# A change to a kernel

A Trainium2 kernel in raw Bass for eight cores. Each change is traced through the code before it is run; then its result is given, and at the end why.

## The inputs

From the reference program:

~~~python
D_MODEL = 1024
BATCH = 4
SEQ = 8192
DEPTH = 1
DEC_BATCH = 32
DEC_SEQ = 64
PAST_LEN = 1024
CHUNK = 64
D_POOL = D_MODEL // 2
POOL_WINDOWS = (2, 4, 8, 16)
N_POOL_GROUPS = 4
POOL_GROUP = D_POOL // N_POOL_GROUPS
POOL_STATE = 15
D_SGU = D_MODEL // 2
N_SGU_GROUPS = 4
SGU_GROUP = D_SGU // N_SGU_GROUPS
SGU_CHUNK = 128
D_IN = 2 * D_POOL + 3 * D_SGU + 2 * D_MODEL
EPS = 1e-6
kernel_name = "pool_sgu_gated_stream_encoder"
def setup_inputs(seed: int = 0) -> dict:
    key = jax.random.key(seed)
    ks = jax.random.split(key, 16)
    f32 = jnp.float32
    def nrm(k, shape, scale):
        return scale * jax.random.normal(k, shape, f32)
    return {
        "x_prompt": nrm(ks[0], (BATCH, SEQ, D_MODEL), 1.0),
        "x_sample": nrm(ks[1], (DEC_BATCH, DEC_SEQ, D_MODEL), 1.0),
        "cache_pool": nrm(ks[2], (DEPTH, DEC_BATCH, POOL_STATE, D_POOL), 1.0),
        "norm_g": 1.0 + nrm(ks[3], (DEPTH, D_MODEL), 0.05),
        "w_in": nrm(ks[4], (DEPTH, D_MODEL, D_IN), D_MODEL ** -0.5),
        "w_pool": nrm(ks[5], (DEPTH, N_POOL_GROUPS, POOL_GROUP, POOL_GROUP), POOL_GROUP ** -0.5),
        "pool_scale": 1.0 + nrm(ks[6], (DEPTH, D_POOL), 0.1),
        "ln_g": 1.0 + nrm(ks[7], (DEPTH, D_SGU), 0.05),
        "ln_b": nrm(ks[8], (DEPTH, D_SGU), 0.02),
        "w_s": nrm(ks[9], (DEPTH, N_SGU_GROUPS, SGU_CHUNK, SGU_CHUNK), SGU_CHUNK ** -0.5),
        "b_s": 1.0 + nrm(ks[10], (DEPTH, N_SGU_GROUPS, SGU_CHUNK), 0.1),
        "w_a": nrm(ks[11], (DEPTH, D_POOL, D_MODEL), D_POOL ** -0.5),
        "w_b": nrm(ks[12], (DEPTH, D_SGU, D_MODEL), D_SGU ** -0.5),
        "w_o": nrm(ks[13], (DEPTH, D_MODEL, D_MODEL), D_MODEL ** -0.5),
        "final_g": 1.0 + nrm(ks[14], (D_MODEL,), 0.05),
    }
~~~

## The kernel

This version passes the check below. Parts that the changes do not touch are left out, as marked.

~~~python
import numpy as np
from contextlib import ExitStack
import concourse.bass as bass
import concourse.mybir as mybir
from concourse.bass_utils import run_bass_kernel_spmd
F32 = mybir.dt.float32
BF16 = mybir.dt.bfloat16
ALU = mybir.AluOpType
AF = mybir.ActivationFunctionType
P = 128
D = 1024
DIN = 4608
DP = 512
TP = 512
TS = 256
H = 16
EPS = 1e-6
WINDOWS = (2, 4, 8, 16)
NPS = 8
NTMP = 10
NX = 5
C_A, C_GA, C_U, C_V, C_GB, C_RA, C_RB = 0, 512, 1024, 1536, 2048, 2560, 3584
class _Op:
    __slots__ = ("eng", "emit", "deps", "token", "is_dma", "name", "needed")
class Sched:
    ENGS = ("pe", "act", "dve", "pool", "sp")
    def __init__(self, nc, stack):
# ... lines 28 to 31 left out
        self.eng_sem = {e: stack.enter_context(nc.semaphore("prog_" + e)) for e in ("pe", "act", "dve", "pool")}
# ... lines 33 to 35 left out
    def _dma_sem(self, name):
        if name not in self.dma_sems:
            self.dma_sems[name] = self.stack.enter_context(self.nc.semaphore("dma_" + name))
            self.dma_cnt[name] = 0
        return self.dma_sems[name]
    def add(self, eng, emit, reads=(), writes=(), dma=None, name=""):
        op = _Op()
        op.eng, op.emit, op.name = eng, emit, name
        op.is_dma = dma is not None
        op.needed = False
        op.token = None
        deps = []
        for k in reads:
            w = self.last_writer.get(k)
            if w is not None:
                deps.append((w, "raw"))
        for k in writes:
            w = self.last_writer.get(k)
            if w is not None:
                deps.append((w, "waw"))
            for r in self.readers.get(k, ()):
                deps.append((r, "war"))
        for k in reads:
            self.readers.setdefault(k, []).append(op)
        for k in writes:
            self.last_writer[k] = op
            self.readers[k] = []
        final = []
        seen = set()
        for d, kind in deps:
            if d is op or id(d) in seen:
                continue
            if (not op.is_dma) and (not d.is_dma) and d.eng == eng == "pe":
                continue
            seen.add(id(d))
            final.append(d)
            d.needed = True
        op.deps = final
        if op.is_dma:
            sem = self._dma_sem(dma)
            self.dma_cnt[dma] += 16
            op.token = (sem, self.dma_cnt[dma])
        self.ops[eng].append(op)
        return op
# ... lines 80 to 101 left out
class Tile:
    def __init__(self, sample, row0, first, last_prompt):
        self.sample = sample
        self.row0 = row0
        self.first = first
        self.last_prompt = last_prompt
        self.T = TS if sample else TP
        self.ns = self.T // P
        self.n32 = []
def build_program(NT):
    nc = bass.Bass("TRN2", target_bir_lowering=False)
    def din(name, shape):
        return nc.dram_tensor(name, list(shape), F32, kind="ExternalInput").ap()
    def dout(name, shape):
        return nc.dram_tensor(name, list(shape), F32, kind="ExternalOutput").ap()
    xp_d = din("xp", [NT * TP, D])
    xh_d = din("xh", [H, D])
    xs_d = din("xs", [TS, D])
    cp_d = din("cp", [60, DP])
    cols_d = din("vecs", [P, 13])
    ident_d = din("ident", [P, P])
    ng_d = din("norm_g", [1, D])
    win_d = din("w_in", [18, P, 2048])
    wpool_d = din("w_pool", [4, P, P])
    lng_d = din("ln_g", [1, DP])
    lnb_d = din("ln_b", [1, DP])
    wst_d = din("w_s", [P, 4, P])
    bs_d = din("b_s", [1, DP])
    wa_d = din("w_a", [4, P, 1024])
    wb_d = din("w_b", [4, P, 1024])
    wo_d = din("w_o", [2, P, 4096])
    fg_d = din("final_g", [1, D])
    yp_d = dout("yp", [NT * TP, D])
    ys_d = dout("ys", [TS, D])
    spp_d = dout("spp", [15, DP])
    sps_d = dout("sps", [60, DP])
# ... lines 138 to 140 left out
    NTT = len(tiles)
    with ExitStack() as st:
        def sb(name, shape, dt):
            return st.enter_context(nc.sbuf_tensor(name, list(shape), dt))
        Win = sb("Win", [P, 18, 8, 256], BF16)
        Wa = sb("Wa", [P, 4, 4, 256], BF16)
        Wb = sb("Wb", [P, 4, 4, 256], BF16)
        Wof = sb("Wo", [P, 4096], F32)
        Wo = Wof[:, :].bitcast(BF16).rearrange("p (h k n) -> p h k n", h=2, k=8)
        Wp = sb("Wp", [P, 4, P], BF16)
        WTp = sb("WTp", [P, 4, P], BF16)
        WTs = sb("WTs", [P, 4, P], BF16)
        g_row = sb("g_row", [P, D], F32)
        fg_row = sb("fg_row", [P, D], F32)
        B2 = sb("B2", [P, 4, P], F32)
        identf = sb("identf", [P, P], F32)
        identb = sb("identb", [P, P], BF16)
        ones = sb("ones", [P, P], F32)
        cols = sb("cols", [P, 16], F32)
        row0 = sb("row0", [1, DP], F32)
        invc = sb("invc", [P, 4, H], F32)
        tmpc = sb("tmpc", [P, H], F32)
        carry = sb("carry", [P, 4, H], F32)
        tails = sb("tails", [P, 4, 64], F32)
        stats = sb("stats", [P, 256], F32)
        xr = [sb("xr%d" % i, [P, D], F32) for i in range(NX)]
        xn = [sb("xn%d" % i, [P, D], BF16) for i in range(2)]
        junk = sb("junk", [P, D], BF16)
        hTf = [sb("hT%d" % i, [P, 8 * TP], BF16) for i in range(2)]
        hTh = sb("hTh", [P, 8, H], BF16)
        tmp = [sb("tmp%d" % i, [P, H + TP], F32) for i in range(NTMP)]
        pa = [sb("pa%d" % i, [P, TP], BF16) for i in range(2)]
        fa = sb("fa", [P, 4, TP], BF16)
        n_buf = sb("n_buf", [P, 4 * DP], BF16)
        s_bf = sb("s_bf", [P, 4, TP], BF16)
        mgf = sb("mg", [P, 2048], F32)
        mg = mgf[:, :].bitcast(BF16).rearrange("p (a b) -> p a b", a=8)
        kx = {}
        ps = [st.enter_context(nc.psum_tensor("ps%d" % i, [P, 512], F32)) for i in range(NPS)]
        S = Sched(nc, st)
        v_ = lambda ap, a: ap.rearrange("p (a b) -> p a b", a=a)
        for ti, t in enumerate(tiles):
            t.b = b = ti % 2
            if t.sample:
                assert b == 1
                t.hT = v_(hTf[1][:, 0:8 * TS], 8)
# ... lines 187 to 205 left out
        kmg = [("mg", j) for j in range(8)]
        def mg_scratch(i):
            return mgf[:, i * 512:(i + 1) * 512], kmg[2 * i:2 * i + 2]
# ... lines 209 to 214 left out
        def take(kind, n):
            k = ctr[kind] % n
            ctr[kind] += 1
            return k
        def stat(n=1):
            slot = take("stat", 32)
            return stats[:, slot * 8:slot * 8 + n], ("stat", slot)
        def next_ps():
            k = take("ps", NPS)
            return ps[k], ("ps", k)
        def next_tmp():
            k = take("tmp", NTMP)
            return tmp[k], ("tmp", k)
        def dma(eng, out, in_, reads, writes, sem, name=""):
            if sem[0] in "cw":
                ctr["uniq"] += 1
                sem = "%s_%d" % (sem, ctr["uniq"])
            return S.add(eng, lambda e, o=out, i=in_: e.dma_start(out=o, in_=i), reads=reads, writes=writes,
                         dma=sem, name=name)
        out_ops = []
        def load_x_sub(t, s, after=()):
            k = take("x", NX)
            kx.setdefault(k, (xr[k], ("x", k)))
            src = (xs_d if t.sample else xp_d)[t.row0 + s * P:t.row0 + (s + 1) * P, :]
            dma("sp", xr[k][:, :], src, list(after), [("x", k)], "x%d" % k, "loadx")
            return k
        def load_block(W, src, key, i, after=()):
            sizes = W.shape[2] * W.shape[3]
            dma("pool", W[:, i, :, :].rearrange("p k n -> p (k n)"), src[i, :, 0:sizes], [],
                [(key, i)] + list(after), "w", key)
        def load_win(c0):
            load_block(Win, win_d, "Win", c0 // 256)
        def win_w(kc, c0):
            return Win[:, c0 // 256, kc, c0 % 256:c0 % 256 + P]
        def quarter(W, kc, j):
            return W[:, j // 2, kc, (j % 2) * P:(j % 2) * P + P]
        def rsqrt_chain(src, pre_scale, rd, nparts=P):
            tt, ktt = stat()
            rs, krs = stat()
            S.add("pool", lambda e: e.tensor_scalar(out=tt[0:nparts, :], in0=src, scalar1=pre_scale, scalar2=EPS,
                                                    op0=ALU.mult, op1=ALU.add), rd, [ktt])
            S.add("pool", lambda e: e.tensor_tensor(out=rs[0:nparts, :], in0=tt[0:nparts, :],
                                                    in1=neghalf[0:nparts, :], op=ALU.pow),
                  [ktt, "neghalf"], [krs])
            return rs, krs
        def prep_square(k, nparts=P):
            ss, kss = stat()
            buf, kb = kx[k]
            S.add("act", lambda e: e.activation(out=junk[0:nparts, :], in_=buf[0:nparts, :], func=AF.Square,
                                                accum_out=ss[0:nparts, :]), [kb], [kss, "junk"])
            rs, krs = rsqrt_chain(ss[0:nparts, :], 1.0 / D, [kss], nparts)
            return k, rs, krs, nparts
        def prep_scale(pk):
            k, rs, krs, nparts = pk
            buf, kb = kx[k]
            xi = take("xn", 2)
            S.add("dve", lambda e: e.scalar_tensor_tensor(
                out=xn[xi][0:nparts, :], in0=buf[0:nparts, :], scalar=rs[0:nparts, :],
                in1=g_row[0:nparts, :], op0=ALU.mult, op1=ALU.mult), [kb, krs, "g_row"], [("xn", xi)])
            return xi
        def bfview(bank):
            return bank[:, :].bitcast(BF16).rearrange("p (k t) -> p k t", k=8)
        def transpose_pe(xi, dst, kdst, n=P):
            bank, bk = next_ps()
            ptv = bfview(bank)
            def tr(e):
                ins = None
                for kc in range(8):
                    ins = e.transpose(out=ptv[:, kc, 0:n], in_=xn[xi][0:n, kc * P:(kc + 1) * P],
                                      identity=identb[0:n, 0:n])
                return ins
            S.add("pe", tr, [("xn", xi), "identb"], [bk])
            return lambda: S.add("act", lambda e: e.activation(out=dst, in_=ptv[:, :, 0:n], func=AF.Copy), [bk],
                                 [kdst])
        def transpose_dma(xi, t, s):
            extra = k_shared if tiles.index(t) == 3 else []
            S.add("sp", lambda e: e.dma_start_transpose(out=t.hT[:, :, s * P:(s + 1) * P], in_=xn[xi][:, :]),
                  reads=[("xn", xi)], writes=[t.khT[s]] + [k for k in extra if k != t.khT[s]],
                  dma="tr%d%d" % (t.b, s), name="xpose")
        def group(cols_n, mms, rk):
            bank, bk = next_ps()
            n = len(mms)
            def mm(e):
                ins = None
                for i, (l, r) in enumerate(mms):
                    ins = e.matmul(out=bank[:, 0:cols_n], lhsT=l, rhs=r, start=(i == 0), stop=(i == n - 1))
                return ins
            S.add("pe", mm, rk, [bk])
            return bank, bk
        def win_group(t, c0):
            return group(t.T, [(win_w(kc, c0), t.hT[:, kc, :]) for kc in range(8)],
                         [("Win", c0 // 256)] + t.khT)
        def v_mm(t, s):
            return group(512, [(t.hT[:, kc, s * P:(s + 1) * P], Win[:, C_V // 256:C_V // 256 + 2, kc, :])
                               for kc in range(8)],
                         [("Win", C_V // 256), ("Win", C_V // 256 + 1), t.khT[s]])
        def v_half(t, s, h, bank, bk):
            i = C_V // 256 + h
            def mm(e):
                ins = None
                for kc in range(8):
                    ins = e.matmul(out=bank[:, h * 256:(h + 1) * 256], lhsT=t.hT[:, kc, s * P:(s + 1) * P],
                                   rhs=Win[:, i, kc, :], start=(kc == 0), stop=(kc == 7))
                return ins
            S.add("pe", mm, [("Win", i), t.khT[s]], [bk])
        def v_norm(t, s, bank, bk):
            st6, k6 = stat(6)
            mv, kmv = stat(2)
            nmr, knm = stat()
            S.add("dve", lambda e: e.bn_stats(out=st6, in_=bank[:, :]), [bk], [k6])
            S.add("dve", lambda e: e.bn_aggr(out=mv, in_=st6), [k6], [kmv])
            rstd, krs = rsqrt_chain(mv[:, 1:2], 1.0, [kmv])
            S.add("pool", lambda e: e.tensor_scalar(out=nmr, in0=mv[:, 0:1], scalar1=rstd, scalar2=-1.0,
                                                    op0=ALU.mult, op1=ALU.mult), [kmv, krs], [knm])
            S.add("act", lambda e: e.activation(out=t.n[:, s, :], in_=bank[:, :], func=AF.Identity,
                                                scale=rstd, bias=nmr), [bk, krs, knm], [t.kn[s]])
            if t.sample:
                n32, kn32 = Wof[:, s * DP:(s + 1) * DP], ("wo_n", s)
                S.add("act", lambda e: e.activation(out=n32, in_=bank[:, :], func=AF.Identity,
                                                    scale=rstd, bias=nmr), [bk, krs, knm, "wo_x"], [kn32])
                t.n32.append((s, n32, kn32))
        lnr = Wof[:, 2048:3072]
        def v_rows_out(t):
            for s, n32, kn32 in t.n32:
                S.add("pool", lambda e, n32=n32: e.tensor_tensor(out=n32, in0=n32, in1=lnr[:, 0:DP],
                                                                 op=ALU.mult), [kn32, "wo_g"], [kn32])
                S.add("pool", lambda e, n32=n32: e.tensor_tensor(out=n32, in0=n32, in1=lnr[:, DP:2 * DP],
                                                                 op=ALU.add), [kn32, "wo_b"], [kn32])
                out_ops.append(dma("sp", sv_d[s * P:(s + 1) * P, :], n32, [kn32], [], "sv%d" % s))
        def tv(buf, lo, hi, sample):
            if sample:
                return buf[:, 0:320].rearrange("p (s l) -> p s l", s=4)[:, :, lo:hi]
            return buf[:, lo:hi]
        def a_group(t, g):
            sl, ksl = next_tmp()
            L = 80 if t.sample else H + TP
# ... lines 351 to 365 left out
            for i in range(g + 1):
# ... lines 367 to 369 left out
                S.add("dve", lambda e, dst=dst, src=src, lo=lo, k=k: e.tensor_tensor(
                    out=tv(dst, lo, L, t.sample), in0=tv(src, lo, L, t.sample), in1=tv(src, lo - k, L - k, t.sample),
                    op=ALU.add), [ksrc], [kdst])
                src, ksrc = dst, kdst
            pi = take("pa", 2)
            pav = pa[pi][:, 0:t.T]
            outv = pav.rearrange("p (s l) -> p s l", s=4) if t.sample else pav
            S.add("dve", lambda e: e.scalar_tensor_tensor(
                out=outv, in0=tv(src, H, L, t.sample), scalar=1.0 / w, in1=tv(sl, H, L, t.sample),
                op0=ALU.mult, op1=ALU.subtract), [ksrc, ksl], [("pa", pi)])
            if t.first:
                S.add("dve", lambda e: e.tensor_tensor(out=tmpc[:, :], in0=src[:, H:2 * H], in1=invc[:, g, :],
                                                       op=ALU.mult), [ksrc, "invc"], ["tmpc"])
                S.add("dve", lambda e: e.tensor_tensor(out=pav[:, 0:H], in0=tmpc[:, :], in1=sl[:, H:2 * H],
                                                       op=ALU.subtract), ["tmpc", ksl], [("pa", pi)])
            if t.sample:
                S.add("dve", lambda e: e.tensor_copy(out=tg, in_=tv(sl, L - H, L, True)), [ksl], [("tails", g)])
            else:
                S.add("dve", lambda e: e.tensor_copy(out=carry[:, g, :], in_=sl[:, TP:TP + H]), [ksl],
                      [("carry", g)])
            return g, pi, sg, ksg
        def a_finish(t, ag):
            g, pi, sg, ksg = ag
            bank, bk = group(t.T, [(Wp[:, g, :], pa[pi][:, 0:t.T])], ["Wp", ("pa", pi)])
            S.add("dve", lambda e: e.scalar_tensor_tensor(
                out=t.fa[:, g, :], in0=bank[:, 0:t.T], scalar=psc_col(g), in1=sg[:, 0:t.T],
                op0=ALU.mult, op1=ALU.mult), [bk, "cols", ksg], [t.kfa[g]])
        def gb_group(t, g):
            bank, bk = win_group(t, C_GB + g * P)
            sg, ksg = next_tmp()
            S.add("act", lambda e: e.activation(out=sg[:, 0:t.T], in_=bank[:, 0:t.T], func=AF.Silu), [bk], [ksg])
            bank2, bk2 = win_group(t, C_U + g * P)
            S.add("dve", lambda e: e.tensor_tensor(out=sg[:, 0:t.T], in0=bank2[:, 0:t.T], in1=sg[:, 0:t.T],
                                                   op=ALU.mult), [bk2, ksg], [ksg])
            return g, sg, ksg
        def z_group(t, gg):
            g, sg, ksg = gg
            bank, bk = next_ps()
            WT = WTs if t.sample else WTp
            def mm(e):
                ins = None
                for s in range(t.ns):
                    ins = e.matmul(out=bank[:, s * P:(s + 1) * P], lhsT=t.n[:, s, g * P:(g + 1) * P],
                                   rhs=WT[:, g, :], start=True, stop=True)
                return ins
            S.add("pe", mm, ["WTs" if t.sample else "WTp"] + t.kn, [bk])
            z, kz = next_tmp()
            if t.sample:
                zv = z[:, 0:TS].rearrange("p (s i) -> p s i", s=4)
                bv = bank[:, 0:TS].rearrange("p (s i) -> p s i", s=4)
                b2 = B2[:, g:g + 1, 0:64].broadcast_to([P, 4, 64])
            else:
                zv = z[:, 0:TP].rearrange("p (s i) -> p s i", s=4)
                bv = bank[:, :].rearrange("p (s i) -> p s i", s=4)
                b2 = B2[:, g:g + 1, :].broadcast_to([P, 4, P])
            S.add("dve", lambda e: e.scalar_tensor_tensor(out=zv, in0=bv, scalar=lng_col(g), in1=b2,
                                                          op0=ALU.mult, op1=ALU.add),
                  [bk, "cols", "B2"], [kz])
            S.add("dve", lambda e: e.tensor_tensor(out=t.s[:, g, :], in0=z[:, 0:t.T], in1=sg[:, 0:t.T],
                                                   op=ALU.mult), [kz, ksg], [t.ks[g]])
        def merge_block(t, j, mid=()):
            T = t.T
            ba, ka = win_group(t, C_RA + j * P)
            sa, ksa = next_tmp()
            S.add("act", lambda e: e.activation(out=sa[:, 0:T], in_=ba[:, 0:T], func=AF.Sigmoid), [ka], [ksa])
            bb, kb = win_group(t, C_RB + j * P)
            sbt, ksb = next_tmp()
            S.add("act", lambda e: e.activation(out=sbt[:, 0:T], in_=bb[:, 0:T], func=AF.Sigmoid), [kb], [ksb])
            for x in mid:
                a_finish(*x)
            ya, kya = group(T, [(quarter(Wa, kc, j), t.fa[:, kc, :]) for kc in range(4)],
                            [("Wa", j // 2)] + t.kfa)
            S.add("dve", lambda e: e.tensor_tensor(out=sa[:, 0:T], in0=ya[:, 0:T], in1=sa[:, 0:T], op=ALU.mult),
                  [kya, ksa], [ksa])
            yb, kyb = group(T, [(quarter(Wb, kc, j), t.s[:, kc, :]) for kc in range(4)],
                            [("Wb", j // 2)] + t.ks)
            S.add("dve", lambda e: e.tensor_tensor(out=sbt[:, 0:T], in0=yb[:, 0:T], in1=sbt[:, 0:T], op=ALU.mult),
                  [kyb, ksb], [ksb])
            S.add("dve", lambda e: e.tensor_tensor(out=t.mg[:, j, :], in0=sa[:, 0:T], in1=sbt[:, 0:T], op=ALU.add),
                  [ksa, ksb], [t.kmg[j]])
# ... lines 450 to 471 left out
        def out_finish(t, o):
# ... lines 473 to 477 left out
            out_ops.append(dma("sp", dst, xr[xk][:, :], [("x", xk)], [], "y%d" % xk, "store"))
        def stage_O(t, xks, last, then=None):
            pend = None
            for s in range(t.ns):
# ... lines 482 to 487 left out
            out_finish(t, pend)
        def state_rows(src, kread, n, outs):
            bank, bk = next_ps()
            def tr(e):
                ins = None
                for g in range(4):
                    ins = e.transpose(out=bank[0:n, g * P:(g + 1) * P], in_=src[:, g, :], identity=identf[:, :])
                return ins
            S.add("pe", tr, kread + ["identf"], [bk])
            sl, ksl = next_tmp()
            S.add("act", lambda e: e.activation(out=sl[0:n, 0:512], in_=bank[0:n, :], func=AF.Copy), [bk], [ksl])
            for i, (r0, dst) in enumerate(outs):
                out_ops.append(dma("sp", dst, sl[r0:r0 + 15, 0:512], [ksl], [], "st%d_%d" % (n, i), "state"))
        cpt = Wof[0:64, 3072:3584]
        def load_tails():
            S.add("dve", lambda e: e.memset(cpt, 0.0), [], ["wo_c"])
            for sg in range(4):
                dma("sp", cpt[sg * H + 1:(sg + 1) * H, :], cp_d[sg * 15:(sg + 1) * 15, :], ["wo_c"],
                    [("cpt", sg)], "c", "cp")
        def spread_tails():
            bank, bk = next_ps()
            def tr(e):
                ins = None
                for g in range(4):
                    ins = e.transpose(out=bank[:, g * 64:(g + 1) * 64], in_=cpt[:, g * P:(g + 1) * P],
                                      identity=identf[0:64, 0:64])
                return ins
            S.add("pe", tr, ["wo_c", "identf"] + [("cpt", sg) for sg in range(4)], [bk])
            S.add("act", lambda e: e.activation(out=tails[:, :, :], in_=bank[:, 0:256].rearrange(
                "p (g l) -> p g l", g=4), func=AF.Copy), [bk], [("tails", g) for g in range(4)])
        WT32, kW32 = mg_scratch(0)
        WS32, kS32 = mg_scratch(1)
        v4 = lambda ap: ap.rearrange("p (g i) -> p g i", g=4)
        WT32v, WS32v = v4(WT32), v4(WS32)
        def load_spatial(eng):
            dma(eng, WT32v[0:64, :, :], wst_d[0:64, :, :], kW32, ["WT0"], "c")
            dma(eng, WT32v[64:128, :, 64:128], wst_d[64:128, :, 64:128], kW32, ["WT1"], "c")
        def load_spatial_s(eng):
            dma(eng, WS32v[0:64, :, 0:64], wst_d[0:64, :, 0:64], kS32, ["WS0"], "c")
            dma(eng, WS32v[64:128, :, 64:128], wst_d[0:64, :, 0:64], kS32, ["WS1"], "c")
        def spread_bs():
            bank, bk = next_ps()
            S.add("pe", lambda e: e.matmul(out=bank[:, :], lhsT=ones[0:1, :], rhs=row0[0:1, :],
                                           start=True, stop=True), ["row0", "ones"], [bk])
            S.add("dve", lambda e: e.tensor_copy(out=B2.rearrange("p g i -> p (g i)"), in_=bank[:, :]), [bk], ["B2"])
        def setup_spatial():
            S.add("act", lambda e: e.activation(out=WTp.rearrange("p g i -> p (g i)"), in_=WT32, func=AF.Copy),
                  kW32 + ["WT0", "WT1"], ["WTp"])
            S.add("act", lambda e: e.activation(out=WTs.rearrange("p g i -> p (g i)"), in_=WS32, func=AF.Copy),
                  kS32 + ["WS0", "WS1"], ["WTs"])
            bank2, bk2 = next_ps()
            S.add("pe", lambda e: e.matmul(out=bank2[:, :], lhsT=ones[:, :], rhs=WT32, start=True, stop=True),
                  kW32 + ["WT0", "WT1", "ones"], [bk2])
            for g in range(4):
                S.add("dve", lambda e, g=g: e.scalar_tensor_tensor(
                    out=B2[:, g, :], in0=bank2[:, g * P:(g + 1) * P], scalar=lnb_col(g), in1=B2[:, g, :],
                    op0=ALU.mult, op1=ALU.add), [bk2, "cols", "B2"], ["B2"])
        def invc_steps():
            S.add("dve", lambda e: e.memset(invc[:, :, :], 0.0), [], ["invc"])
            for g, w in enumerate(WINDOWS):
                for i in range(w - 1):
                    S.add("dve", lambda e, g=g, i=i, w=w: e.memset(invc[:, g, i:i + 1], 1.0 / (i + 1) - 1.0 / w),
                          [], ["invc"])
        def make_invc():
            for g, w in enumerate(WINDOWS):
                S.add("dve", lambda e, g=g, w=w: e.tensor_scalar(
                    out=invc[:, g, :], in0=invc[:, g, :], scalar1=first_col, scalar2=1.0 / w,
                    op0=ALU.mult, op1=ALU.add), ["cols"], ["invc"])
        t0, t1 = tiles[0], tiles[1]
        dma("act", g_row[:, :], ng_d.partition_broadcast(P), [], ["g_row"], "c")
        x0 = [load_x_sub(t0, 0)]
        load_win(C_V)
        load_win(C_V + 256)
        dma("act", identf[:, :], ident_d[:, :], [], ["identf"], "c")
        dma("act", row0[:, :], bs_d[:, :], [], ["row0"], "c")
        dma("act", cols[:, 0:13], cols_d[:, :], [], ["cols"], "c")
        S.add("dve", lambda e: e.memset(ones[:, :], 1.0), [], ["ones"])
        S.add("dve", lambda e: e.memset(neghalf, -0.5), [], ["neghalf"])
        warm, kwarm = stat()
        S.add("act", lambda e: e.activation(out=warm, in_=ones[:, 0:1], func=AF.Square), ["ones"], [kwarm])
        S.add("dve", lambda e: e.memset(WT32v[64:128, :, 0:64], 0.0), [], kW32)
        S.add("dve", lambda e: e.memset(WS32, 0.0), [], kS32)
        load_spatial("act")
        x0 += [load_x_sub(t0, s) for s in range(1, 4)]
        xsk = [load_x_sub(t1, 0)]
        kx["s1"] = (Wof[:, 0:1024], "wo_x")
        kx["h"] = (Wof[:, 1024:2048], "wo_h")
        dma("sp", kx["h"][0][0:H, :], xh_d[:, :], [], ["wo_h"], "c", "loadxh")
        dma("sp", kx["s1"][0], xs_d[P:2 * P, :], [], ["wo_x"], "c", "loadx")
        load_spatial_s("sp")
        load_tails()
        dma("sp", lnr[:, 0:DP], lng_d.partition_broadcast(P), [], ["wo_g"], "c")
        dma("sp", lnr[:, DP:2 * DP], lnb_d.partition_broadcast(P), [], ["wo_b"], "c")
        order = [C_GB, C_U, C_GB + 256, C_U + 256, C_A, C_GA, "Wp", C_A + 256, C_GA + 256]
        for i in range(4):
            order += [C_RA + i * 256, C_RB + i * 256, ("Wa", i), ("Wb", i)]
        kwo = [["wo_x", "wo_h", ("wo_n", 0), ("wo_n", 1)], ["wo_g", "wo_b", "wo_c"] + [("cpt", i) for i in range(4)]]
        def load_weights(n):
            for _ in range(min(n, len(order))):
                w = order.pop(0)
                if w == "Wp":
                    dma("pool", Wp[:, :, :], wpool_d.rearrange("g c d -> c g d"), [], ["Wp"], "w", "wp")
                elif isinstance(w, int):
                    load_win(w)
                else:
                    load_block({"Wa": Wa, "Wb": Wb}[w[0]], {"Wa": wa_d, "Wb": wb_d}[w[0]], *w)
        invc_steps()
        make_invc()
        S.add("dve", lambda e: e.tensor_copy(out=identb[:, :], in_=identf[:, :]), ["identf"], ["identb"])
        spread_bs()
        subs = [(t0, s) for s in range(4)] + [(t1, s) for s in range(2)]
        xk = x0 + xsk + ["s1"]
        vb = {}
        def start_scale(i):
            pk = prep_square(xk[i])
            load_weights(1)
            return prep_scale(pk)
        def start_xpose(i, xi):
            t, s = subs[i]
            return transpose_pe(xi, t.hT[:, :, s * P:(s + 1) * P], t.khT[s])
        def start_v(i, h=None):
            if i not in vb:
                vb[i] = next_ps()
            for hh in range(2) if h is None else (h,):
                v_half(*subs[i], hh, *vb[i])
        def start_norm(i):
            v_norm(*subs[i], *vb[i])
        c = start_xpose(0, start_scale(0))
        xi = start_scale(1)
        c()
        start_v(0, 0)
        c = start_xpose(1, xi)
        xi = start_scale(2)
        c()
        start_v(1, 0)
        c = start_xpose(2, xi)
        xi = start_scale(3)
        c()
        start_v(2, 0)
        for i in range(3):
            start_v(i, 1)
        c = start_xpose(3, xi)
        xi = start_scale(4)
        c()
        start_norm(0)
        start_v(3)
        c = start_xpose(4, xi)
        xih = prep_scale(prep_square("h", H))
        xi = start_scale(5)
        c()
        start_norm(1)
        load_weights(1)
        ch = transpose_pe(xih, hTh[:, :, :], "hTh", H)
        start_v(4)
        c = start_xpose(5, xi)
        ch()
        c()
        start_norm(2)
        load_weights(1)
        start_v(5)
        start_norm(3)
        load_weights(1)
        setup_spatial()
        spread_tails()
        start_norm(4)
        start_norm(5)
        load_weights(len(order))
        v_rows_out(t1)
        for h in range(2):
            load_block(Wo, wo_d, "Wo", h, kwo[h])
        def carry_in(g):
            bankh, bkh = group(H, [(win_w(kc, C_A + g * P), hTh[:, kc, :]) for kc in range(8)],
                               [("Win", g // 2), "hTh"])
            S.add("act", lambda e: e.activation(out=carry[:, g, :], in_=bankh[:, 0:H], func=AF.Copy), [bkh],
                  [("carry", g)])
        def stage_A(ts):
            pend = []
            for g in range(4):
                for t in ts:
                    if t.first:
                        carry_in(g)
                    if len(pend) == 2:
                        a_finish(*pend.pop(0))
                    ag = a_group(t, g)
                    if len(ts) == 1 and pend:
                        a_finish(*pend.pop(0))
                    pend.append((t, ag))
            return pend
        def stage_B(ts, pend):
            gbs = []
            for g in range(4):
                for t in ts:
                    gg = gb_group(t, g)
                    if pend:
                        a_finish(*pend.pop(0))
                    if len(gbs) == len(ts):
                        z_group(*gbs.pop(0))
                    gbs.append((t, gg))
            for x in gbs:
                z_group(*x)
        def stage_M(t, nxt, nx, mid=()):
            pks = []
            def scale_next():
                if pks:
                    s, pk = pks.pop(0)
                    transpose_dma(prep_scale(pk), nxt, s)
            for j in range(8):
                merge_block(t, j, mid if j == 0 else ())
                scale_next()
                if nx is not None and j < nxt.ns:
                    pks.append((j, prep_square(nx[j])))
            while pks:
                scale_next()
        def load_next(t, after=()):
            return [load_x_sub(t, s, after) for s in range(t.ns)]
        stage_B([t0, t1], [])
        pend = stage_A([t0, t1])
        state_rows(tails, [("tails", g) for g in range(4)], 64,
                   [(sg * H + 1, sps_d[sg * 15:(sg + 1) * 15, :]) for sg in range(4)])
        nx = load_next(tiles[2], [("Wb", 3)])
        dma("sp", fg_row[:, :], fg_d.partition_broadcast(P), [], ["fg_row"], "c")
        stage_M(t0, None, None, pend)
        stage_M(t1, tiles[2], nx)
        res0 = load_next(t0)
        res1 = [load_x_sub(t1, 0)]
        stage_O(t0, res0, False, lambda: res1.append(load_x_sub(t1, 1)))
        stage_O(t1, res1, False)
        prev = None
        for ti in range(2, NTT):
            t = tiles[ti]
            nxt = tiles[ti + 1] if ti + 1 < NTT else None
            for s in range(t.ns):
                v_norm(t, s, *v_mm(t, s))
            if prev is not None:
                stage_O(prev[0], prev[1], False)
            pend = stage_A([t])
# ... lines 724 to 738 left out
            def _(eng):
                S.emit_engine("sp", eng)
            @block.tensor
            def _(eng):
                S.emit_engine("pe", eng)
            @block.scalar
            def _(eng):
                S.emit_engine("act", eng)
            @block.vector
            def _(eng):
                S.emit_engine("dve", eng)
            @block.gpsimd
            def _(eng):
                S.emit_engine("pool", eng)
    return nc
_PROG_CACHE = {}
def kernel(x_prompt, x_sample, cache_pool, norm_g, w_in, w_pool, pool_scale, ln_g, ln_b, w_s, b_s,
# ... lines 756 to 758 left out
    B, SEQ, _ = x_prompt.shape
    DB, DS, _ = x_sample.shape
    n_cores = 8
    assert B * 2 == n_cores and DB == 4 * n_cores and DS == 64
    half = SEQ // 2
    NT = half // TP
    assert NT * TP == half
    if NT not in _PROG_CACHE:
        _PROG_CACHE[NT] = build_program(NT)
    nc = _PROG_CACHE[NT]
    def blocks(w, kc, nb, width):
        w = f(w).reshape(kc, P, nb, width)
        return np.ascontiguousarray(w.transpose(2, 1, 0, 3)).reshape(nb, P, kc * width)
    shared = {
        "ident": np.eye(P, dtype=np.float32),
        "norm_g": f(norm_g).reshape(1, D),
        "w_in": blocks(w_in, 8, 18, 256),
        "w_pool": f(w_pool).reshape(4, P, P),
        "ln_g": f(ln_g).reshape(1, DP),
        "ln_b": f(ln_b).reshape(1, DP),
        "w_s": np.ascontiguousarray(f(w_s).reshape(4, P, P).transpose(2, 0, 1)),
        "b_s": f(b_s).reshape(1, DP),
        "w_a": blocks(w_a, 4, 4, 256),
        "w_b": blocks(w_b, 4, 4, 256),
# ... lines 783 to 785 left out
    vec_cols = np.concatenate([f(v).reshape(4, P).T for v in (ln_g, ln_b, pool_scale)], axis=1)
    in_maps = []
    for c in range(n_cores):
        sq, hf = c // 2, c % 2
        m = dict(shared)
        m["xp"] = np.ascontiguousarray(x_prompt[sq, hf * half:(hf + 1) * half, :])
        if hf == 0:
            m["xh"] = np.zeros((H, D), np.float32)
        else:
            m["xh"] = np.ascontiguousarray(x_prompt[sq, half - H:half, :])
        m["xs"] = np.ascontiguousarray(x_sample[4 * c:4 * c + 4].reshape(TS, D))
        m["cp"] = np.ascontiguousarray(cache_pool[0, 4 * c:4 * c + 4].reshape(60, DP))
        first = np.full((P, 1), 1.0 if hf == 0 else 0.0, np.float32)
        m["vecs"] = np.ascontiguousarray(np.concatenate([vec_cols, first], axis=1))
        in_maps.append(m)
    res = run_bass_kernel_spmd(nc, in_maps, core_ids=list(range(n_cores)))
    outs = res.results
    y_prompt = np.empty((B, SEQ, D), np.float32)
    y_sample = np.empty((DB, DS, D), np.float32)
    st_pp = np.empty((1, B, 15, DP), np.float32)
    st_ps = np.empty((1, DB, 15, DP), np.float32)
    st_v = np.empty((1, DB, DS, DP), np.float32)
    for c in range(n_cores):
        sq, hf = c // 2, c % 2
# ... lines 810 to 818 left out
~~~

## The check

Each version is built for the chip and then run in the instruction-level simulator with its race detector on. The run must end, and the outputs must be finite and agree with the reference within bounds. A version can fail by a data race, a semaphore race, a deadlock, NaN or inf, wrong values, a read of memory that it has not written, or a refusal by the build. The simulator fills memory that was never written with NaN and refuses most reads of bytes that still belong to an earlier tile.

## Change 1, to the kernel above

~~~diff
--- before.py
+++ after.py
@@ -118,8 +118,7 @@
     xh_d = din("xh", [H, D])
     xs_d = din("xs", [TS, D])
     cp_d = din("cp", [60, DP])
-    cols_d = din("vecs", [P, 13])
-    ident_d = din("ident", [P, P])
+    pack_d = din("pack", [P, P + 13])
     ng_d = din("norm_g", [1, D])
     win_d = din("w_in", [18, P, 2048])
     wpool_d = din("w_pool", [4, P, P])
@@ -153,11 +152,14 @@
         g_row = sb("g_row", [P, D], F32)
         fg_row = sb("fg_row", [P, D], F32)
         B2 = sb("B2", [P, 4, P], F32)
-        identf = sb("identf", [P, P], F32)
+        pack = sb("packs", [P, P + 16], F32)
+        identf = pack[:, 0:P]
         identb = sb("identb", [P, P], BF16)
         ones = sb("ones", [P, P], F32)
-        cols = sb("cols", [P, 16], F32)
+        cols = pack[:, P:P + 16]
         row0 = sb("row0", [1, DP], F32)
+        grow = sb("grow", [1, D], F32)
+        ibase = sb("ibase", [P, H], F32)
         invc = sb("invc", [P, 4, H], F32)
         tmpc = sb("tmpc", [P, H], F32)
         carry = sb("carry", [P, 4, H], F32)
@@ -270,7 +272,7 @@
             xi = take("xn", 2)
             S.add("dve", lambda e: e.scalar_tensor_tensor(
                 out=xn[xi][0:nparts, :], in0=buf[0:nparts, :], scalar=rs[0:nparts, :],
-                in1=g_row[0:nparts, :], op0=ALU.mult, op1=ALU.mult), [kb, krs, "g_row"], [("xn", xi)])
+                in1=g_row[0:nparts, :], op0=ALU.mult, op1=ALU.mult), [kb, krs, ("g_row", 0), ("g_row", 1)], [("xn", xi)])
             return xi
         def bfview(bank):
             return bank[:, :].bitcast(BF16).rearrange("p (k t) -> p k t", k=8)
@@ -317,7 +319,7 @@
                                    rhs=Win[:, i, kc, :], start=(kc == 0), stop=(kc == 7))
                 return ins
             S.add("pe", mm, [("Win", i), t.khT[s]], [bk])
-        def v_norm(t, s, bank, bk):
+        def v_norm(t, s, bank, bk, dve=False):
             st6, k6 = stat(6)
             mv, kmv = stat(2)
             nmr, knm = stat()
@@ -326,8 +328,12 @@
             rstd, krs = rsqrt_chain(mv[:, 1:2], 1.0, [kmv])
             S.add("pool", lambda e: e.tensor_scalar(out=nmr, in0=mv[:, 0:1], scalar1=rstd, scalar2=-1.0,
                                                     op0=ALU.mult, op1=ALU.mult), [kmv, krs], [knm])
-            S.add("act", lambda e: e.activation(out=t.n[:, s, :], in_=bank[:, :], func=AF.Identity,
-                                                scale=rstd, bias=nmr), [bk, krs, knm], [t.kn[s]])
+            if dve:
+                S.add("dve", lambda e: e.tensor_scalar(out=t.n[:, s, :], in0=bank[:, :], scalar1=rstd, scalar2=nmr,
+                                                       op0=ALU.mult, op1=ALU.add), [bk, krs, knm], [t.kn[s]])
+            else:
+                S.add("act", lambda e: e.activation(out=t.n[:, s, :], in_=bank[:, :], func=AF.Identity,
+                                                    scale=rstd, bias=nmr), [bk, krs, knm], [t.kn[s]])
             if t.sample:
                 n32, kn32 = Wof[:, s * DP:(s + 1) * DP], ("wo_n", s)
                 S.add("act", lambda e: e.activation(out=n32, in_=bank[:, :], func=AF.Identity,
@@ -379,7 +385,7 @@
                 op0=ALU.mult, op1=ALU.subtract), [ksrc, ksl], [("pa", pi)])
             if t.first:
                 S.add("dve", lambda e: e.tensor_tensor(out=tmpc[:, :], in0=src[:, H:2 * H], in1=invc[:, g, :],
-                                                       op=ALU.mult), [ksrc, "invc"], ["tmpc"])
+                                                       op=ALU.mult), [ksrc, ("invc", g)], ["tmpc"])
                 S.add("dve", lambda e: e.tensor_tensor(out=pav[:, 0:H], in0=tmpc[:, :], in1=sl[:, H:2 * H],
                                                        op=ALU.subtract), ["tmpc", ksl], [("pa", pi)])
             if t.sample:
@@ -394,14 +400,20 @@
             S.add("dve", lambda e: e.scalar_tensor_tensor(
                 out=t.fa[:, g, :], in0=bank[:, 0:t.T], scalar=psc_col(g), in1=sg[:, 0:t.T],
                 op0=ALU.mult, op1=ALU.mult), [bk, "cols", ksg], [t.kfa[g]])
-        def gb_group(t, g):
-            bank, bk = win_group(t, C_GB + g * P)
+        def gb_mm(t, g):
+            return win_group(t, C_GB + g * P)
+        def gb_act(t, bank, bk):
             sg, ksg = next_tmp()
             S.add("act", lambda e: e.activation(out=sg[:, 0:t.T], in_=bank[:, 0:t.T], func=AF.Silu), [bk], [ksg])
+            return sg, ksg
+        def gb_u(t, g, sg, ksg):
             bank2, bk2 = win_group(t, C_U + g * P)
             S.add("dve", lambda e: e.tensor_tensor(out=sg[:, 0:t.T], in0=bank2[:, 0:t.T], in1=sg[:, 0:t.T],
                                                    op=ALU.mult), [bk2, ksg], [ksg])
             return g, sg, ksg
+        def gb_group(t, g, early):
+            sg = early[(t, g)] if (t, g) in early else gb_act(t, *gb_mm(t, g))
+            return gb_u(t, g, *sg)
         def z_group(t, gg):
             g, sg, ksg = gg
             bank, bk = next_ps()
@@ -542,39 +554,44 @@
                 S.add("dve", lambda e, g=g: e.scalar_tensor_tensor(
                     out=B2[:, g, :], in0=bank2[:, g * P:(g + 1) * P], scalar=lnb_col(g), in1=B2[:, g, :],
                     op0=ALU.mult, op1=ALU.add), [bk2, "cols", "B2"], ["B2"])
-        def invc_steps():
-            S.add("dve", lambda e: e.memset(invc[:, :, :], 0.0), [], ["invc"])
-            for g, w in enumerate(WINDOWS):
-                for i in range(w - 1):
-                    S.add("dve", lambda e, g=g, i=i, w=w: e.memset(invc[:, g, i:i + 1], 1.0 / (i + 1) - 1.0 / w),
-                          [], ["invc"])
+        def invc_base():
+            for i in range(H):
+                S.add("dve", lambda e, i=i: e.memset(ibase[:, i:i + 1], 1.0 / (i + 1)), [], [("ib", i)])
         def make_invc():
             for g, w in enumerate(WINDOWS):
                 S.add("dve", lambda e, g=g, w=w: e.tensor_scalar(
+                    out=invc[:, g, :], in0=ibase[:, :], scalar1=-1.0 / w, scalar2=0.0, op0=ALU.add, op1=ALU.max),
+                    [("ib", i) for i in range(H)], [("invc", g)])
+            for g, w in enumerate(WINDOWS):
+                S.add("dve", lambda e, g=g, w=w: e.tensor_scalar(
                     out=invc[:, g, :], in0=invc[:, g, :], scalar1=first_col, scalar2=1.0 / w,
-                    op0=ALU.mult, op1=ALU.add), ["cols"], ["invc"])
+                    op0=ALU.mult, op1=ALU.add), ["cols", ("invc", g)], [("invc", g)])
         t0, t1 = tiles[0], tiles[1]
-        dma("act", g_row[:, :], ng_d.partition_broadcast(P), [], ["g_row"], "c")
+        dma("act", grow[:, :], ng_d[:, :], [], ["grow"], "c")
         x0 = [load_x_sub(t0, 0)]
         load_win(C_V)
         load_win(C_V + 256)
-        dma("act", identf[:, :], ident_d[:, :], [], ["identf"], "c")
-        dma("act", row0[:, :], bs_d[:, :], [], ["row0"], "c")
-        dma("act", cols[:, 0:13], cols_d[:, :], [], ["cols"], "c")
+        dma("act", pack[:, 0:P + 13], pack_d[:, :], [], ["identf", "cols"], "c")
         S.add("dve", lambda e: e.memset(ones[:, :], 1.0), [], ["ones"])
         S.add("dve", lambda e: e.memset(neghalf, -0.5), [], ["neghalf"])
         warm, kwarm = stat()
         S.add("act", lambda e: e.activation(out=warm, in_=ones[:, 0:1], func=AF.Square), ["ones"], [kwarm])
+        for _ in range(4):
+            bankw, bkw = next_ps()
+            S.add("pe", lambda e, bankw=bankw: e.matmul(out=bankw[:, 0:P], lhsT=ones[:, :], rhs=ones[:, :], start=True,
+                                                        stop=True), ["ones"], [bkw])
+        invc_base()
         S.add("dve", lambda e: e.memset(WT32v[64:128, :, 0:64], 0.0), [], kW32)
         S.add("dve", lambda e: e.memset(WS32, 0.0), [], kS32)
-        load_spatial("act")
         x0 += [load_x_sub(t0, s) for s in range(1, 4)]
         xsk = [load_x_sub(t1, 0)]
         kx["s1"] = (Wof[:, 0:1024], "wo_x")
         kx["h"] = (Wof[:, 1024:2048], "wo_h")
+        dma("sp", kx["s1"][0], xs_d[P:2 * P, :], [], ["wo_x"], "c", "loadx")
+        dma("sp", row0[:, :], bs_d[:, :], [], ["row0"], "c")
+        load_spatial("sp")
+        load_spatial_s("sp")
         dma("sp", kx["h"][0][0:H, :], xh_d[:, :], [], ["wo_h"], "c", "loadxh")
-        dma("sp", kx["s1"][0], xs_d[P:2 * P, :], [], ["wo_x"], "c", "loadx")
-        load_spatial_s("sp")
         load_tails()
         dma("sp", lnr[:, 0:DP], lng_d.partition_broadcast(P), [], ["wo_g"], "c")
         dma("sp", lnr[:, DP:2 * DP], lnb_d.partition_broadcast(P), [], ["wo_b"], "c")
@@ -591,17 +608,20 @@
                     load_win(w)
                 else:
                     load_block({"Wa": Wa, "Wb": Wb}[w[0]], {"Wa": wa_d, "Wb": wb_d}[w[0]], *w)
-        invc_steps()
-        make_invc()
-        S.add("dve", lambda e: e.tensor_copy(out=identb[:, :], in_=identf[:, :]), ["identf"], ["identb"])
-        spread_bs()
+        for h in range(2):
+            bankg, bkg = next_ps()
+            S.add("pe", lambda e, h=h, bankg=bankg: e.matmul(out=bankg[:, :], lhsT=ones[0:1, :],
+                                                             rhs=grow[0:1, h * 512:(h + 1) * 512],
+                                                             start=True, stop=True), ["grow", "ones"], [bkg])
+            S.add("dve", lambda e, h=h, bankg=bankg: e.tensor_copy(out=g_row[:, h * 512:(h + 1) * 512],
+                                                                   in_=bankg[:, :]), [bkg], [("g_row", h)])
         subs = [(t0, s) for s in range(4)] + [(t1, s) for s in range(2)]
         xk = x0 + xsk + ["s1"]
         vb = {}
-        def start_scale(i):
+        def start_square(i):
             pk = prep_square(xk[i])
             load_weights(1)
-            return prep_scale(pk)
+            return pk
         def start_xpose(i, xi):
             t, s = subs[i]
             return transpose_pe(xi, t.hT[:, :, s * P:(s + 1) * P], t.khT[s])
@@ -611,46 +631,46 @@
             for hh in range(2) if h is None else (h,):
                 v_half(*subs[i], hh, *vb[i])
         def start_norm(i):
-            v_norm(*subs[i], *vb[i])
-        c = start_xpose(0, start_scale(0))
-        xi = start_scale(1)
-        c()
-        start_v(0, 0)
-        c = start_xpose(1, xi)
-        xi = start_scale(2)
-        c()
-        start_v(1, 0)
-        c = start_xpose(2, xi)
-        xi = start_scale(3)
-        c()
-        start_v(2, 0)
+            v_norm(*subs[i], *vb[i], True)
+        early = {}
+        pk = start_square(0)
+        S.add("act", lambda e: e.activation(out=identb[:, :], in_=identf, func=AF.Copy), ["identf"], ["identb"])
+        c = start_xpose(0, prep_scale(pk))
+        for i in range(1, 4):
+            xi = prep_scale(start_square(i))
+            c()
+            c = start_xpose(i, xi)
+            start_v(i - 1, 0)
         for i in range(3):
             start_v(i, 1)
-        c = start_xpose(3, xi)
-        xi = start_scale(4)
+        xi = prep_scale(start_square(4))
         c()
         start_norm(0)
+        c = start_xpose(4, xi)
         start_v(3)
-        c = start_xpose(4, xi)
-        xih = prep_scale(prep_square("h", H))
-        xi = start_scale(5)
+        xi = prep_scale(start_square(5))
         c()
         start_norm(1)
+        c = start_xpose(5, xi)
+        eb0 = gb_mm(t0, 0)
+        start_norm(2)
+        c()
+        start_v(4)
+        eb1 = gb_mm(t0, 1)
+        start_norm(3)
+        start_v(5)
         load_weights(1)
-        ch = transpose_pe(xih, hTh[:, :, :], "hTh", H)
-        start_v(4)
-        c = start_xpose(5, xi)
+        ch = transpose_pe(prep_scale(prep_square("h", H)), hTh[:, :, :], "hTh", H)
         ch()
-        c()
-        start_norm(2)
-        load_weights(1)
-        start_v(5)
-        start_norm(3)
-        load_weights(1)
+        early[(t0, 0)] = gb_act(t0, *eb0)
+        early[(t0, 1)] = gb_act(t0, *eb1)
+        start_norm(4)
+        start_norm(5)
+        load_weights(2)
+        spread_bs()
         setup_spatial()
         spread_tails()
-        start_norm(4)
-        start_norm(5)
+        make_invc()
         load_weights(len(order))
         v_rows_out(t1)
         for h in range(2):
@@ -673,11 +693,11 @@
                         a_finish(*pend.pop(0))
                     pend.append((t, ag))
             return pend
-        def stage_B(ts, pend):
+        def stage_B(ts, pend, early=()):
             gbs = []
             for g in range(4):
                 for t in ts:
-                    gg = gb_group(t, g)
+                    gg = gb_group(t, g, early)
                     if pend:
                         a_finish(*pend.pop(0))
                     if len(gbs) == len(ts):
@@ -685,7 +705,7 @@
                     gbs.append((t, gg))
             for x in gbs:
                 z_group(*x)
-        def stage_M(t, nxt, nx, mid=()):
+        def stage_M(t, nxt, nx, mid=(), at2=None):
             pks = []
             def scale_next():
                 if pks:
@@ -694,19 +714,21 @@
             for j in range(8):
                 merge_block(t, j, mid if j == 0 else ())
                 scale_next()
+                if j == 2 and at2 is not None:
+                    at2()
                 if nx is not None and j < nxt.ns:
                     pks.append((j, prep_square(nx[j])))
             while pks:
                 scale_next()
         def load_next(t, after=()):
             return [load_x_sub(t, s, after) for s in range(t.ns)]
-        stage_B([t0, t1], [])
+        stage_B([t0, t1], [], early)
         pend = stage_A([t0, t1])
-        state_rows(tails, [("tails", g) for g in range(4)], 64,
-                   [(sg * H + 1, sps_d[sg * 15:(sg + 1) * 15, :]) for sg in range(4)])
         nx = load_next(tiles[2], [("Wb", 3)])
         dma("sp", fg_row[:, :], fg_d.partition_broadcast(P), [], ["fg_row"], "c")
-        stage_M(t0, None, None, pend)
+        stage_M(t0, None, None, pend, lambda: state_rows(
+            tails, [("tails", g) for g in range(4)], 64,
+            [(sg * H + 1, sps_d[sg * 15:(sg + 1) * 15, :]) for sg in range(4)]))
         stage_M(t1, tiles[2], nx)
         res0 = load_next(t0)
         res1 = [load_x_sub(t1, 0)]
@@ -770,7 +792,6 @@
         w = f(w).reshape(kc, P, nb, width)
         return np.ascontiguousarray(w.transpose(2, 1, 0, 3)).reshape(nb, P, kc * width)
     shared = {
-        "ident": np.eye(P, dtype=np.float32),
         "norm_g": f(norm_g).reshape(1, D),
         "w_in": blocks(w_in, 8, 18, 256),
         "w_pool": f(w_pool).reshape(4, P, P),
@@ -796,7 +817,7 @@
         m["xs"] = np.ascontiguousarray(x_sample[4 * c:4 * c + 4].reshape(TS, D))
         m["cp"] = np.ascontiguousarray(cache_pool[0, 4 * c:4 * c + 4].reshape(60, DP))
         first = np.full((P, 1), 1.0 if hf == 0 else 0.0, np.float32)
-        m["vecs"] = np.ascontiguousarray(np.concatenate([vec_cols, first], axis=1))
+        m["pack"] = np.ascontiguousarray(np.concatenate([np.eye(P, dtype=np.float32), vec_cols, first], axis=1))
         in_maps.append(m)
     res = run_bass_kernel_spmd(nc, in_maps, core_ids=list(range(n_cores)))
     outs = res.results
~~~

### Trace

1. The diff in order.
- DRAM inputs `vecs` and `ident` become `pack` [128, 141].
- SBUF: `identf` and `cols` become slices of `packs` [128, 144] F32. `grow` [1, 1024] F32 and `ibase` [128, 16] F32 are new.
- `prep_scale` reads `("g_row", 0)` and `("g_row", 1)`.
- `v_norm` gains `dve`, which moves the bf16 normalisation from ACT to DVE.
- `invc` keys become per group. `gb_group` is split into three functions with an `early` dictionary.
- `invc_base` and `make_invc` build the table from `ibase`.
- The startup DMAs are reordered, four warm-up matmuls are added, and `g_row` is spread by two PE matmuls.
- The startup order changes, `state_rows` moves into `stage_M`, and the host packs the input.

2. Packed input. Host columns: 128 + 12 + 1 = 141, matching `pack_d` and `pack[:, 0:P + 13]`. Columns 13 to 15 of `cols` stay outside the DMA, as before. The definitions of `neghalf` and `first_col` are in left-out lines. One DMA writes both keys `identf` and `cols`, so each reader waits on it. `identb` is written by an ACT copy before the first transpose is added. This closes.

3. Is the `invc` arithmetic equal? For w=4: i=0 gives 1-1/4, i=2 gives 1/3-1/4, i=3 gives 0, and i=15 gives max(1/16-1/4, 0)=0. The removed memsets gave the same values, with zeros from i=w-1. All 16 `("ib", i)` keys are read before use, and each second op reads `("invc", g)`. The values agree.

4. `g_row` is written in halves 0:512 and 512:1024 from `ones[0:1,:]` times `grow`, in banks 4 and 5. Readers name both keys. Each output is 512 fp32 columns, exactly one bank. Closed by `[bkg], [("g_row", h)]`.

5. Does a PSUM bank wrap round while still holding unread data? Warm-up takes 0-3 and g_row takes 4, 5. xpose0 takes 6, xpose1 takes 7, v0 takes 0, xpose2 takes 1, v1 takes 2, xpose3 takes 3, v2 takes 4. After norm(0): xpose4 takes 5, v3 takes 6. After norm(1): xpose5 takes 7, eb0 takes 0, and bank 0's readers are already recorded. After norm(2): v4 takes 1, eb1 takes 2. After norm(3): v5 takes 3, the halo takes 4. The gb activations read 0 and 2, and norms 4 and 5 read 1 and 3. Then `spread_bs` 5, `setup_spatial` 6, `spread_tails` 7. Every reuse follows the last recorded reader, so the war edges cover it. Half 1's `start` clears bits of a finished half 0, which is harmless.

6. Data readiness. `start_v(i - 1, 0)` follows the `c()` that writes that `khT`. `start_v(3)` follows xpose3's `c()`, and `eb0` needs all four t0 keys, which are then written. Win block 8 is loaded by the first `load_weights(1)`. `xn` alternates 0,1,0,1,0,1 and the halo uses 0, each after the prior transpose was added. Early tmp slots 0 and 1 are consumed at (t0,0) and (t0,1), long before ten further takes. The state drain at j=2 takes one tmp whose DMA reader is recorded.

7. Could this hang? Every edge made by `add` points to an op added earlier, and each queue keeps add order, so the graph has no cycle from these lines. `emit_engine` is partly left out. Moving `load_spatial` to sp keeps its edge to the DVE memsets through `kW32`.

8. The DVE normalisation: for subs 4 and 5 the tile is the sample tile. DVE runs `tensor_scalar(... in0=bank[:, :]`, reading `[bk, krs, knm]`. ACT runs the `n32` activation, reading `[bk, krs, knm, "wo_x"]`. Is either ordered behind the other? Both are readers of `bk`, and `add` makes no edge between two readers. Formerly both sat on ACT. The Trainium skill's PSUM page states that ScalarE-read with VectorE-read on one bank and quadrant at once raises PSUM_COLLISION. With banks 1 and 3 this is a possible overlap, both becoming ready at the same pool op `knm`. The suspicion stands as a possible conflict.

9. SBUF space. The kernel parks startup data in `Wof` and `mgf`, so the total deserves bytes per partition.
- Win 73728, Wa 8192, Wb 8192, Wo 16384: 106496.
- Wp, WTp, WTs 3072: 109568. g_row and fg_row 8192: 117760. B2 2048: 119808.
- identf 512 and cols 64: 120384. identb 256, ones 512, row0 2048: 123200.
- invc 256, tmpc 64, carry 256, tails 1024, stats 1024: 125824.
- xr 5 x 4096 = 20480: 146304. xn 4096, junk 2048: 152448. hT 16384, hTh 256: 169088.
- tmp 10 x 2112 = 21120: 190208. pa 2048: 192256. fa, n_buf, s_bf 12288: 204544. mg 8192: 212736.

The Trainium skill's SBUF page gives 224 KiB less 16 KiB of descriptor scratch, about 208 KiB = 212992 bytes. The earlier kernel fits with 256 bytes to spare, which agrees with its passing.

10. The change replaces 512 + 64 by `packs` 144 x 4 = 576, so nothing is gained there. `grow` has one row, but takes 4096 bytes of the free dimension. Can a one-partition tensor escape that cost? The allocator reserves the bytes on all 128 partitions. `ibase` adds 64. The new total is 212736 + 4160 = 216896, which is 3904 above 212992. No tensor is removed or shrunk elsewhere in the diff, and all are held in the same `ExitStack` for the whole program, so no range is released. The allocation does not fit.

11. Weighing: the space overrun is independent of schedule and is met while the program is built, before any instruction runs. The unordered ACT and DVE reads of banks 1 and 3 come behind it and depend on timing. The remaining doubt is the exact usable size, given as approximate. The forecast is a build refusal for lack of SBUF space.

Verdict before the run: the build refuses it (chance of passing: 10 in 100).

### Result

The version was refused by the build.

~~~text
AssertionError: ran out of SBUF while allocating tensor mg (dt.float32[128, 2048]); need 8192B, have 4128B (base=225216, top=229344)
  line 789, in kernel: _PROG_CACHE[NT] = build_program(NT)
  line 178, in build_program: mgf = sb("mg", [P, 2048], F32)
  line 143, in sb: return st.enter_context(nc.sbuf_tensor(name, list(shape), dt))
~~~

## Trying a fix

Step 10 found this: `grow` [1, 1024] takes 4096 bytes and `ibase` 64. The message's `mg` needs 8192B, has 4128B, so 4064 must go. Row 0 of `fg_row`, idle until its late DMA, can hold the staging row under the `fg_row` key.

~~~diff
--- before.py
+++ after.py
@@ -159,5 +159,5 @@
         cols = pack[:, P:P + 16]
         row0 = sb("row0", [1, DP], F32)
-        grow = sb("grow", [1, D], F32)
+        grow = fg_row[0:1, :]
         ibase = sb("ibase", [P, H], F32)
         invc = sb("invc", [P, 4, H], F32)
@@ -568,5 +568,5 @@
                     op0=ALU.mult, op1=ALU.add), ["cols", ("invc", g)], [("invc", g)])
         t0, t1 = tiles[0], tiles[1]
-        dma("act", grow[:, :], ng_d[:, :], [], ["grow"], "c")
+        dma("act", grow[:, :], ng_d[:, :], [], ["fg_row"], "c")
         x0 = [load_x_sub(t0, 0)]
         load_win(C_V)
@@ -613,5 +613,5 @@
             S.add("pe", lambda e, h=h, bankg=bankg: e.matmul(out=bankg[:, :], lhsT=ones[0:1, :],
                                                              rhs=grow[0:1, h * 512:(h + 1) * 512],
-                                                             start=True, stop=True), ["grow", "ones"], [bkg])
+                                                             start=True, stop=True), ["fg_row", "ones"], [bkg])
             S.add("dve", lambda e, h=h, bankg=bankg: e.tensor_copy(out=g_row[:, h * 512:(h + 1) * 512],
                                                                    in_=bankg[:, :]), [bkg], [("g_row", h)])
~~~

Removing `grow` lowers base to 221120; with `mg` it ends at 229312, 32 bytes below top 229344. Both matmuls read key `fg_row`, so the later DMA of `final_g` waits for them and for the first DMA. Any later tensor in left-out lines above 32 bytes would fail. The unordered ACT and DVE reads of sample banks 1 and 3 remain; being reads only, they probably pass the race detector, though step 8's chip hazard stays. Chance of passing: 86 in 100.

The patched version failed with a data race.

~~~text
PsumBankConflict: PSUM bank conflict (core 0): DVE READ(ps1) and the earlier Activation READ(ps1) both use PSUM bank 1, partitions 0-31, and nothing orders them: the earlier instruction is Activation instruction #21 and engine DVE is only synchronized with Activation instructions through #17. Two engines may not access one 2048-byte PSUM bank within the same 32-partition quadrant at the same time, reads included and whether or not their bytes overlap (here partitions 0-127 on Activation and 0-127 on DVE): the bank is one single-ported RAM per partition and the hardware does not arbitrate. On trn2 the NEFF runs to completion and NRT reports TRAINIUM_NC_ERROR_TYPE_PSUM_COLLISION (NRT_EXEC_COMPLETED_WITH_ERR, code 1004), a colliding read can return corrupted data and a colliding Activation or DVE write is mostly dropped; measured for every pairing of a PE write, an Activation read or write and a DVE read or write in one block, clean across quadrants and across banks. Order the two with a semaphore wait, or put them on different banks. (neuron-cc's scheduler fences such pairs, in a pass 
~~~

### A second try, on top of the first

The run shows the space fault gone: the program builds, and the fault that step 8 suspected shows. The message is cut at its end. Its bank 1 holds sub 4: `start_v(4)` takes `ps1` after xpose2 has left it. Counting ACT's additions, its two DMAs included, gives three up to `warm`, then `identb`, seven squares, seven transpose copies and two `gb_act`, twenty in all; #21 is the `n32` activation of sub 4. DVE has synchronised only through #17, the halo square. `start_norm` passing `True` set it off: `tensor_scalar` on DVE and `n32` on ACT both read the bank, and `add` orders no two readers. Sub 5 in bank 3 repeats it. An edge is one repair; `n32` reading `t.kn[s]`, which the DVE op writes, gives it for both and keeps that op on DVE.

~~~diff
--- before.py
+++ after.py
@@ -338,5 +338,5 @@
                 n32, kn32 = Wof[:, s * DP:(s + 1) * DP], ("wo_n", s)
                 S.add("act", lambda e: e.activation(out=n32, in_=bank[:, :], func=AF.Identity,
-                                                    scale=rstd, bias=nmr), [bk, krs, knm, "wo_x"], [kn32])
+                                                    scale=rstd, bias=nmr), [bk, krs, knm, "wo_x", t.kn[s]], [kn32])
                 t.n32.append((s, n32, kn32))
         lnr = Wof[:, 2048:3072]
~~~

The new raw edge makes ACT wait for DVE's last read of banks 1 and 3, while `bn_stats` was already ordered through `krs`. The edge points to an op added just before, so no cycle arises; no bytes or semaphores are added. Subs 0 to 3 have only DVE readers, and the other printed startup banks have at most one reading engine each. What remains is a hidden conflict in left-out lines, or in the reordered startup. Chance of passing: 87 in 100.

The patched version passed the check.

The run confirms that the `t.kn[s]` edge cures the bank conflict for the check, with the space repair in place; the patched version was not run on a chip. The bf16 normalisation stays on DVE. Neither run refused the `fg_row` reuse, though the readers of `final_g` are in left-out lines. The first try's "probably pass the race detector" was false.

## Why change 1 failed

A one-partition tensor takes its free-dimension bytes on every partition, as step 10 applied; the limit is the allocator's. Before the change, the DMA broadcast `norm_g` straight into `g_row`, with no staging row.

The second rule, from the Trainium skill's PSUM page, is that two engines may not use one bank and quadrant at once, reads included. `add` makes no edge between readers; ACT's single queue had kept both activations apart.

On a chip. The build refuses this version, so no program exists and nothing reaches a chip.

The trace in hindsight. The forecast was right, and for the real cause: steps 9 and 10 decided it. Step 9, "256 bytes to spare", is false: the message implies 96. Step 10, "3904 above 212992", is false for the real allocator: the shortfall is 8192 - 4128 = 4064. The tensor sum of 216896 recounts correctly; the message's base and top leave 160 bytes less than the step assumed. The doubt about the exact usable size is settled.

Step 8's suspicion held: once the space fault was gone, the check refused the unordered ACT and DVE reads of bank 1. Sub 5 in bank 3 has the same lines. Step 11 was loose in tying this to timing alone, since the check refuses such a pair for want of an order. In the patched version the `n32` activation also reads `t.kn[s]`, which DVE writes, and that version passed. Steps 2 and 7 leaned in part on left-out lines.

To carry over. When a change adds SBUF tensors to a kernel that is nearly full, sum the bytes per partition of all tensors held at once, and charge a one-row tensor its full free-dimension size. When it moves one of two reads of a PSUM bank to another engine, and they touch the same quadrant with nothing else ordering them, give the two reads an edge, because a tracker that ignores pairs of readers will not.
